# A change to a kernel

A Trainium2 kernel in raw Bass. Each change is traced through the code before it is run; then its result is given, and at the end why.

## The inputs

From the reference program:

~~~python
D_MODEL = 1024
BATCH = 1
SEQ = 512
DEPTH = 2
N_MIXERS = 2
CONV_CH = D_MODEL
CONV_KERNEL = 31
GMLP_CHUNK = 128
GMLP_GROUPS = 8
GMLP_DFF = 2 * D_MODEL
GMLP_HALF = GMLP_DFF // 2
GMLP_GROUP_CH = GMLP_HALF // GMLP_GROUPS
FFN_HIDDEN = 2816
FFN_CONV = 3
DEEPNORM_ALPHA = (2.0 * DEPTH) ** 0.25
DEEPNORM_BETA = (8.0 * DEPTH) ** -0.25
LN_EPS = 1e-5
N_CONV_LAYERS = (DEPTH + 1) // 2
N_GMLP_LAYERS = DEPTH // 2
kernel_name = "hybrid_conformer_gmlp_deepnorm"
_drawn_inputs = setup_inputs
def setup_inputs(seed: int = 0) -> dict:
    key = jax.random.key(seed)
    ks = iter(jax.random.split(key, 32))
    def nrm(shape, std):
        return jax.random.normal(next(ks), shape, jnp.float32) * std
    def xavier_out(shape):
        fan_in, fan_out = shape[-2], shape[-1]
        return nrm(shape, DEEPNORM_BETA * (2.0 / (fan_in + fan_out)) ** 0.5)
    na, nb, d = N_CONV_LAYERS, N_GMLP_LAYERS, D_MODEL
    inp = {}
    inp["x"] = nrm((BATCH, SEQ, d), 1.0)
    inp["conv_w_in"] = nrm((na, d, 2 * CONV_CH), d ** -0.5)
    inp["conv_b_in"] = nrm((na, 2 * CONV_CH), 0.02)
    inp["conv_w_dw"] = nrm((na, CONV_KERNEL, CONV_CH), CONV_KERNEL ** -0.5)
    inp["conv_b_dw"] = nrm((na, CONV_CH), 0.02)
    inp["conv_ln_g"] = 1.0 + nrm((na, CONV_CH), 0.05)
    inp["conv_ln_b"] = nrm((na, CONV_CH), 0.02)
    inp["conv_w_out"] = xavier_out((na, CONV_CH, d))
    inp["conv_b_out"] = nrm((na, d), 0.02)
    inp["gmlp_w_in"] = nrm((nb, d, GMLP_DFF), d ** -0.5)
    inp["gmlp_b_in"] = nrm((nb, GMLP_DFF), 0.02)
    inp["gmlp_ln_g"] = 1.0 + nrm((nb, GMLP_HALF), 0.05)
    inp["gmlp_ln_b"] = nrm((nb, GMLP_HALF), 0.02)
    inp["gmlp_w_s"] = nrm((nb, GMLP_GROUPS, GMLP_CHUNK, GMLP_CHUNK), 0.5 * GMLP_CHUNK ** -0.5)
    inp["gmlp_b_s"] = 1.0 + nrm((nb, GMLP_GROUPS, GMLP_CHUNK), 0.1)
    inp["gmlp_w_out"] = xavier_out((nb, GMLP_HALF, d))
    inp["gmlp_b_out"] = nrm((nb, d), 0.02)
    inp["ffn_w_up"] = nrm((DEPTH, d, 2 * FFN_HIDDEN), d ** -0.5)
    inp["ffn_b_up"] = nrm((DEPTH, 2 * FFN_HIDDEN), 0.02)
    inp["ffn_w_dw"] = nrm((DEPTH, FFN_CONV, 2 * FFN_HIDDEN), FFN_CONV ** -0.5)
    inp["ffn_b_dw"] = nrm((DEPTH, 2 * FFN_HIDDEN), 0.02)
    inp["ffn_w_down"] = xavier_out((DEPTH, FFN_HIDDEN, d))
    inp["ffn_b_down"] = nrm((DEPTH, d), 0.02)
    inp["norm1_g"] = 1.0 + nrm((DEPTH, d), 0.05)
    inp["norm1_b"] = nrm((DEPTH, d), 0.02)
    inp["norm2_g"] = 1.0 + nrm((DEPTH, d), 0.05)
    inp["norm2_b"] = nrm((DEPTH, d), 0.02)
    return inp
def setup_inputs(seed=0):
    import zlib
    import numpy as np
    out = dict(_drawn_inputs(seed))
    spreads = {}
    factors = {'conv_b_in': 8.0,
     'conv_b_dw': 6.127,
     'conv_ln_g': 4.127,
     'conv_ln_b': 8.0,
     'conv_b_out': 4.019,
     'gmlp_b_in': 8.0,
     'gmlp_ln_g': 8.0,
     'gmlp_ln_b': 42.643,
     'gmlp_b_out': 4.05,
     'ffn_b_up': 5.427,
     'ffn_b_dw': 5.555,
     'ffn_b_down': 2.798,
     'gmlp_b_s': 2.877}
    for name, (base, spread) in spreads.items():
        noise = np.random.default_rng([zlib.crc32(name.encode()), seed]).standard_normal(out[name].shape)
        drawn = base * np.exp(spread * noise) if base else spread * noise
        out[name] = __import__('jax').numpy.asarray(drawn.astype(out[name].dtype))
    for name, factor in factors.items():
        out[name] = (out[name] * factor).astype(out[name].dtype)
    return out
~~~

## The kernel

This version passes the check below. Parts that the changes do not touch are left out, as marked.

~~~python
import concourse.bass as bass
from concourse import mybir
P = 128
D = 1024
SEQ = 512
DEPTH = 2
NT = SEQ // P
KD = D // P
HID = 2816
KH = HID // P
KQ = KH // 2
HALF = 512
# ... lines 13 to 19 left out
UNIT = 1024
# ... lines 21 to 38 left out
LEAD = 3
FIRST = 2
SLICE = 2
# ... lines 42 to 63 left out
BY_DMA = range(LEAD + 2, U_CONV_OUT + 2)
LO_DMAS = [[LEAD + 2], [LEAD + 3], [LEAD + 4]] + [[u, u + 1] for u in range(LEAD + 5, U_CONV_OUT, 2)] + [[U_CONV_OUT], [U_CONV_OUT + 1]]
LO_DMA = {u: d for d in LO_DMAS for u in d}
HCOLS = SEQ // 2
HALVES = [slice(0, HCOLS), slice(HCOLS, SEQ)]
# ... lines 69 to 72 left out
HQ = SEQ // 2
S_FROM, S_TO = 2, 10
NS = S_TO - S_FROM
T_SLOTS = (0, 1, 3, 6)
S_ROWS, TF_ROWS, TH_ROWS = slice(0, 2), slice(2, 6), slice(6, 10)
CHUNKS = (slice(0, S_TO // 2), slice(S_TO // 2, S_TO))
# ... lines 79 to 98 left out
def build_trunk(nc, x_tm_d, x_fm_d, weights_d, params_d, rows_d, spatial_d, out_d):
# ... lines 100 to 129 left out
    xh = place("xh", [P, KD, SEQ], f32r)
    xl = place("xl", [P, KD, SEQ], f32r)
# ... lines 132 to 149 left out
    made = place("made", [P, 8, KQ, HQ], f32, h0)
    parts = place("parts", [P, 8, KQ, HQ], f32r, h0)
    def slot_of(tile, i):
        return tile[:, i, :, :]
    a11, a21, a12, a22 = [slot_of(made, i) for i in (2, 4, 5, 7)]
    a11h, a11l, a12h, a12l = [slot_of(parts, i) for i in (1, 0, 6, 3)]
    n5, n5h, n5l = slot_of(made, 4), slot_of(parts, 1), slot_of(parts, 4)
    s2, s2h, s2l = slot_of(made, 2), slot_of(parts, 6), slot_of(parts, 3)
    s4, s4h, s4l = slot_of(made, 5), slot_of(parts, 0), slot_of(parts, 5)
    v7, v7h, v7l = slot_of(made, 2), slot_of(parts, 1), slot_of(parts, 2)
    a22h, a22l = slot_of(parts, 6), slot_of(parts, 7)
    sum4h, sum4l, v2h, v2l = [parts[:, i, S_ROWS, :].rearrange("p k n -> p (k n)") for i in T_SLOTS]
# ... lines 162 to 168 stand in the diff
    p165 = [place(f"p165_{t}", [P, HALF], f32, h0 + o) for t, o in enumerate((33792, 35840))]
    at[0] = h0 + 8 * quarter
    assert at[0] <= nc.sbuf_usable_end, (at[0], nc.sbuf_usable_end)
    hend = at[0]
    at[0] = h0
    CW = PAD + SEQ
    xraw = place("xraw", [P, KD, SEQ], f32)
    glu = place("glu", [P, 2, CW], f32)
    gluh = place("gluh", [P, 2, CW], f32r)
    glul = place("glul", [P, 2, CW], f32r)
    sig = place("sig", [P, SEQ], f32)
# ... lines 180 to 197 left out
    bh = place("bh", [P, UNIT], f32r, h0 + T_SLOTS[0] * slot_size + row2)
    bl = place("bl", [P, UNIT], f32r, h0 + T_SLOTS[1] * slot_size + row2)
    scaled_up = place("scaled_up", [P, D], f32, h0 + T_SLOTS[2] * slot_size + row2)
    squares_up = place("squares_up", [P, D], f32, h0 + T_SLOTS[3] * slot_size + row2)
# ... lines 202 to 215 left out
    ps = nc.alloc_psum_tensor("ps", [P, 8, 512], f32)
    sem = nc.alloc_semaphore
# ... lines 218 to 235 left out
    x_hi = sem("x_hi")
    x_lo = sem("x_lo")
# ... lines 238 to 272 left out
    g_in = sem("g_in")
    v_in = sem("v_in")
    tap = sem("tap")
    LATER = FTAPS - 1
    PAD_TAPS = 2 * 2 * LATER
    tapb_ok = sem("tapb_ok")
    t_sum = sem("t_sum")
    t_hi = sem("t_hi")
    t_lo = sem("t_lo")
    s_sum = sem("s_sum")
    s_hi = sem("s_hi")
    s_lo = sem("s_lo")
# ... lines 285 to 292 stand in the diff
    h_lo = sem("h_lo")
    w_copied = [sem(f"w_copied{i}") for i in range(KQ)]
    w_sum = [sem(f"w_sum{j}") for j in range(AHEAD)]
    a_sum = sem("a_sum")
    s4_sum = sem("s4_sum")
    v7_sum = sem("v7_sum")
    a_hi = sem("a_hi")
    a_lo = sem("a_lo")
    p3_end = sem("p3_end")
    u_ok = sem("u_ok")
    q_ok = sem("q_ok")
    q_add = sem("q_add")
# ... lines 305 to 325 left out
    XC = X0 + 2 * KD
    XN = [XC + 2 * NT * (n + 1) for n in range(3)]
# ... lines 328 to 336 left out
    B0 = [0, 0, 4, 4]
    B1 = [4, 4, 0, 0]
    def split_at(u):
# ... lines 340 to 345 left out
        if u >= LATE:
            k = slice(2 * (u - LATE), 2 * (u - LATE) + 2)
            return xh[:, k, :].rearrange("p k n -> p (k n)"), xl[:, k, :].rearrange("p k n -> p (k n)")
# ... lines 349 to 378 left out
    def strassen_pair(u):
        for layer in range(DEPTH):
            i, c = divmod(u - U_UP[layer], 4)
            if S_FROM <= i < S_TO and c >= 2:
                return layer * NS + i - S_FROM, c
# ... lines 384 to 386 left out
    def quarter_of(x, k, t):
        return x[:, 4 * k:4 * k + 4, t * HQ:(t + 1) * HQ]
    def group(g):
        return slice(g * GROUP, min((g + 1) * GROUP, KQ))
    def products_at(n):
        return B0[n], B0[n] + 2, B1[n], B1[n] + 2, B0[n], B0[n] + 2, B1[n] + 2
# ... lines 393 to 403 left out
        for layer in range(DEPTH):
# ... lines 405 to 414 left out
    def _(eng):
# ... lines 416 to 423 left out
        for k in range(KD):
            if k % SLICE == 0:
                cols = slice(k * P, (k + SLICE) * P)
                eng.dma_start(raw[:, 0:FIRST, cols], weights_d[0:FIRST, :, cols].rearrange("o p n -> p o n")
# ... lines 428 to 462 left out
    def _(eng):
# ... lines 464 to 477 left out
        eng.affine_select(out=ident[:, :], in_=ident[:, :], compare_op=ALU.not_equal, fill=1.0, base=0,
                          pattern=[[-1, P]], channel_multiplier=1).then_inc(const_ok, 1)
# ... lines 480 to 490 left out
        def add_last(h, first, last):
            j = KD - 1
            for i in range(first, last):
# ... lines 494 to 498 left out
        def diagonals(j, first, last):
            n = last - first
            c = j * TAPS + PE_FROM[j] + first
            for dst, src, o in ((diagh, par, C_CDW_W), (diagl, dwl, 0)):
                w = src[:, o + c:o + c + n].rearrange("p (n o) -> p n o", o=1).broadcast_to([P, n, P])
                ins = eng.affine_select(out=dst[:, first:last, :], in_=w, compare_op=ALU.is_equal, fill=0.0,
# ... lines 505 to 509 left out
        eng.affine_select(out=diagf[1][:, 0:n, :], in_=w, compare_op=ALU.is_equal, fill=0.0,
                          base=0, pattern=[[0, n], [-1, P]], channel_multiplier=1).then_inc(diag_p, 1)
# ... lines 512 to 517 left out
        lo(LEAD + 2)
        add_products(0, range(4, 6))
        lo(LEAD + 3)
# ... lines 521 to 523 left out
        for j in range(1, KD):
            if j < KD - 1:
                lo(2 * j + LEAD + 1 if j > 1 else LEAD + 4)
# ... lines 527 to 542 left out
        first, second = slice(0, HALF), slice(HALF, UNIT)
# ... lines 544 to 548 left out
        def summed_weights(layer):
# ... lines 550 to 561 left out
            for step in range(5 * KQ):
# ... lines 563 to 567 left out
                if phase == 0:
                    eng.wait_ge(w_copied[i], 16 * 3 * (layer + 1))
                    issue(i, to[i, :, first], w2[i, :, first], ALU.add)
                    issue(i, to[KQ + i, :, second], w2[i, :, second], ALU.add)
                elif phase == 1:
                    issue(i, to[i, :, second], to[i, :, first])
# ... lines 574 to 581 left out
        def fourth_sum(to, i):
            return to[2 * KQ + i // 2, :, second if i % 2 else first]
        def up_sums(layer):
            eng.wait_ge(x_lo, XN[2 * layer])
# ... lines 586 to 592 left out
        eng.affine_select(out=wsraw[:, :, :], in_=wsraw[:, :, :], compare_op=ALU.is_ge, fill=0.0,
                          base=0, pattern=[[0, GROUPS], [1, P]], channel_multiplier=-1).then_inc(ws_m, 1)
# ... lines 595 to 604 left out
        eng.tensor_scalar(veps[:, t:t + 1], sqs[:, t:t + 1], 1.0 / D, eps_gap, ALU.mult, ALU.subtract).then_inc(eps_ok, 1)
        root(k, t, 1)
    @block.scalar
    def _(eng):
        def his(units):
            for u in units:
                if u < UNITS:
                    wait_split(eng, u)
                    eng.wait_ge(raw_in[u % RAW], loads_of(u % RAW) + u // RAW * 16)
                    eng.activation(split_at(u)[0], raw[:, u % RAW, :], ACT.Copy).then_inc(w_hi, 1)
                    if u in BY_DMA:
                        eng.activation(split_at(u)[1], raw[:, u % RAW, :], ACT.Copy, scale=-1.0).then_inc(w_neg, 1)
# ... lines 617 to 625 left out
        for k in range(KD):
            if k % SLICE == 0:
                s = k // SLICE
                eng.wait_ge(first_in[s], 16)
                ins = eng.activation(slice_of(wh, s), slice_of(raw, s), ACT.Copy)
                ins.then_inc(first_hi, 1) if k + SLICE < KD else ins.then_inc(w_hi, FIRST)
            eng.wait_ge(xfm_in[k], 16)
            eng.activation(xh[:, k, :], xraw[:, k, :], ACT.Copy).then_inc(x_hi, 1)
        his(range(FIRST, LEAD + 1))
        eng.wait_ge(par_in, 16)
        eng.wait_ge(const_ok, 3)
        def diagonals(j, taps):
            for q in taps:
                c = j * TAPS + PE_FROM[j] + q
                w = par[:, C_CDW_W + c:C_CDW_W + c + 1]
                if j < KD - 1:
                    if j > 2 and q < PE_TAPS[j - 2]:
                        eng.wait_ge(dw_pe, j - 2)
                    last = eng.activation(diagf[j % 2][:, q, :], ident[:, :], ACT.Copy, scale=w)
                else:
                    eng.wait_ge(dw_ok, 2)
                    eng.activation(diagh[:, q, :], ident[:, :], ACT.Copy, scale=w)
                    last = eng.activation(diagl[:, q, :], ident[:, :], ACT.Copy, scale=dwl[:, c:c + 1])
                diag_left[j] -= 1
                if diag_left[j] == 0:
                    last.then_inc(diag, 1)
        def begun(j, k, bank):
# ... lines 653 to 655 left out
            eng.activation(ps[:, bank, :], glu[:, j % 2, k:k + SEQ], ACT.Copy, scale=par[:, c:c + 1]).then_inc(own_ok, 1)
        def products(j, first, last):
            for i in range(first, last):
# ... lines 659 to 669 left out
                eng.activation(dst, glu[:, j % 2, k:k + SEQ], ACT.Copy, scale=par[:, c:c + 1]).then_inc(gp_prod, 1)
        def last_products(h, first, last):
            j = KD - 1
            for i in range(first, last):
# ... lines 674 to 687 left out
                eng.activation(dst, glu[:, j % 2, k:k + HCOLS], ACT.Copy, scale=par[:, c:c + 1]).then_inc(gp_prod, 1)
        def ct_out(j):
            eng.wait_ge(ct_pe, j + 1)
            eng.activation(ctm[:, :, j * P:(j + 1) * P],
                           ps[:, CT, :].rearrange("p (t n) -> p t n", t=NT), ACT.Copy).then_inc(ct_ok, 1)
        def last_ct_out(h):
            eng.wait_ge(ct_stat, h + 1)
            eng.activation(ctm[:, h * HT:(h + 1) * HT, D - P:D],
                           ps[:, CT, HALVES[h]].rearrange("p (t n) -> p t n", t=HT), ACT.Copy).then_inc(ct_ok, 1)
# ... lines 697 to 710 left out
        his([LEAD + 1, LEAD + 2])
        products(0, 4, 5)
        his([LEAD + 3])
# ... lines 714 to 716 left out
        his([LEAD + 4])
        for j in range(1, CHAINED):
# ... lines 719 to 724 left out
            if j == 2:
                eng.wait_ge(bo1_in, 16)
                eng.activation(brow[:, :], brow[:, :], ACT.Copy, scale=1.0 / ALPHA).then_inc(bo1_ok, 1)
# ... lines 728 to 733 left out
            his([2 * j + LEAD + 3])
            products(j, GP_TAPS[j] - 1, GP_TAPS[j])
            if j + 1 < CHAINED:
                his([2 * j + LEAD + 4])
# ... lines 738 to 752 left out
        eng.activation(gluh[:, 1, PAD:CW], glu[:, 1, PAD:CW], ACT.Copy).then_inc(glu_hi, 1)
# ... lines 754 to 757 left out
        his([U_CONV_OUT + 1])
        ct_out(KD - 2)
        last_products(1, 4, LAST_GP[1])
        his([U_CONV_OUT + 2])
        last_ct_out(0)
        ahead = {3: U_CONV_OUT + 3, 11: U_CONV_OUT + 4, 13: U_CONV_OUT + 5, 15: U_CONV_OUT + 6}
        for i in range(2 * KD):
            h, k = divmod(i, KD)
            eng.wait_ge(zt, i + 1)
            if i >= 2:
                eng.wait_ge(x_lo, X0 + i - 1)
# ... lines 769 to 771 left out
            eng.activation(xh[:, k, HALVES[h]], slb[:, i % 2, HALVES[h]], ACT.Copy).then_inc(x_hi, 1)
            if i == 6:
                last_ct_out(1)
            if i in ahead:
                his([ahead[i]])
        his(range(U_CONV_OUT + 7, U_UP0 + 2))
        eng.wait_ge(res0_ok, 16 * NT)
        row(brow[:, :], R_BO2, bo_in)
        def squared(n, t):
            eng.wait_ge(mean_ok, n * NT + t + 1)
            eng.activation(squares_at[n][:, :], res[:, t, :], ACT.Square, bias=negm[:, t:t + 1],
                           accum_out=sqs[:, t:t + 1]).then_inc(sq_ok, 1)
        def block_hi(n, t, q):
# ... lines 785 to 790 stand in the diff
                    block_hi(n, t - 1, 0)
                squared(n, t)
                if n < 3:
                    if t > 0:
# ... lines 795 to 800 stand in the diff
        def ffn_up(layer, u0, bank0):
            first_tap = PAD_TAPS * (layer + 1) + 2 * LATER * KH * layer
            slot0 = IN_RING.index(u0 + RING) % RING
            if layer == 0:
                eng.wait_ge(tapb_ok, 2)
            other = 4 - bank0
            x_bank, y_bank = ps[:, bank0 + 3, 0:HQ], ps[:, bank0 + 2, 0:HQ]
            z_second = ps[:, other + 1, 0:HQ]
            two, three = [(slot0 + c) % RING for c in (2, 3)]
            raw2, raw3 = [(u0 + c) % RAW for c in (2, 3)]
            m0 = layer * NS - S_FROM
            pads = ((gpad, g_in), (vpad, v_in))
            in_banks = (ps[:, other + 2, :], ps[:, other + 3, :])
            in_sbuf = (gacc[:, :], vacc[:, :])
            def ahead(i, c):
                slot, part = (slot0 + c + LEAD) % RING, (u0 + c + LEAD) % RAW
                eng.wait_ge(w_used, i * 4 + (u0 + c + LEAD - RING + 1))
                eng.wait_ge(raw_in[part], i * 16 + loads_of(part) + 16 * ((u0 + c + LEAD) // RAW))
                eng.activation(wh[:, slot, :], raw[:, part, :], ACT.Copy).then_inc(w_hi, 1)
# ... lines 820 to 839 left out
            def high(i, q):
                eng.wait_ge(pr, i * 2 + (q + layer * KH + 1))
                h, f = ((a11h, a11), (a12h, a12))[q]
                eng.activation(h[:, bass.ds(i, 1), :], f[:, bass.ds(i, 1), :], ACT.Copy).then_inc(h_hi, 1)
            def regular(i, split, accs, last=False):
                for q in range(2):
                    split(2 * q)
                    started(i, q, 0, accs)
                    split(2 * q + 1)
                    started(i, q, 1, accs)
                    gate(i, q, accs)
                if last:
                    for q in range(2):
                        high(i, q)
            def kept(v, t, bank):
                eng.activation(held[v][t], bank, ACT.Copy).then_inc(snap, 1)
            def second(i):
                eng.wait_ge(raw_in[raw3], i * 16 + loads_of(raw3) + 16 * ((u0 + 3) // RAW))
                eng.activation(v2h, raw[:, raw3, HALF:UNIT], ACT.Copy).then_inc(w_hi, 1)
            def token_parts(js):
                for j in js:
                    eng.wait_ge(t_sum, T_SUMS * layer + T_ENDS[j])
                    eng.activation(t_h[j], t_f[j], ACT.Copy).then_inc(t_hi, 1)
            def strassen(i, more, between=None):
                eng.wait_ge(w_used, i * 4 + u0)
                eng.wait_ge(s_sum, i * 4 + (4 * m0 + 2))
                eng.activation(wh[:, three, :], raw[:, raw3, :], ACT.Copy).then_inc(s_hi, 1)
                eng.wait_ge(s_sum, i * 4 + (4 * m0 + 3))
                eng.activation(sum2h[:, :], raw[:, raw2, 0:HALF], ACT.Copy).then_inc(s_hi, 1)
                eng.wait_ge(s_sum, i * 4 + (4 * m0 + 4))
                eng.activation(sum4h, raw[:, raw2, HALF:UNIT], ACT.Copy).then_inc(s_hi, 1)
                started(i, 0, 0, in_banks)
                if between:
                    between()
                ahead(i, 1)
                started(i, 0, 1, in_banks)
                eng.wait_ge(st_pe, i * 5 + (5 * m0 + 1))
                kept(0, 0, x_bank)
                gate(i, 0, in_banks)
                ahead(i, 2)
                eng.wait_ge(st_pe, i * 5 + (5 * m0 + 2))
                kept(1, 1, y_bank)
                eng.wait_ge(st_pe, i * 5 + (5 * m0 + 3))
                kept(0, 1, x_bank)
                ahead(i, 3)
                eng.wait_ge(st_pe, i * 5 + (5 * m0 + 4))
                kept(1, 0, z_second)
                if more:
                    second(i + 1)
                products_read(i, 1)
                for v, (buf, signal) in enumerate(pads):
                    eng.wait_ge(st_rd, i * 4 + (4 * m0 + 2 * v + 2))
                    eng.activation(in_banks[v], buf[:, FPAD:], ACT.Identity, scale=par[:, bass.ds(newest_at(i, 1, v), 1)],
                                   bias=par[:, bass.ds(column(i, 1, v) + C_FDW_B, 1)]).then_inc(signal, 1)
                gate(i, 1, in_banks)
            def first_strassen(c):
                ahead(S_FROM - 1, c)
                if c == 0:
                    eng.wait_ge(bo_in, 16 * (2 * layer + 1))
# ... lines 899 to 905 stand in the diff
                    eng.wait_ge(pr, 2 * S_TO + layer * KH)
                if c in (1, 3):
# ... lines 908 to 916 stand in the diff
            regular(KQ - 1, highs, in_sbuf, True)
        def ffn_down(layer, n, u0, rows):
            def hi_of(to, of, g):
                eng.activation(to[:, group(g), :], of[:, group(g), :], ACT.Copy).then_inc(a_hi, 1)
            for i in range(3 * KQ):
                his([u0 + LEAD + i])
                if i == ROWS_AT:
                    rows()
                if i == KQ:
                    eng.wait_ge(c_rd, READS * layer + R_P1 + 2)
                    eng.activation(p16[:, :, :], ps[:, B0[n]:B0[n] + 2, :], ACT.Copy).then_inc(u_ok, 1)
# ... lines 928 to 945 left out
            if n == 3:
                eng.wait_ge(norm_in, 32 * 4)
                eng.wait_ge(q_ok, 4 * DEPTH)
                eng.activation(ps[:, GROW_BANK:GROW_BANK + 2, :], grow[:, :].rearrange("p (b n) -> p b n", b=2),
                               ACT.Copy).then_inc(grow_ok, 1)
            his([u0 + 3 * KQ + 3])
            if n == 3:
                his([u0 + 3 * KQ + 4, u0 + 3 * KQ + 5])
            squared(n, 0)
            if n < 3:
                his([u0 + 3 * KQ + 4])
            eng.wait_ge(sq_ok, n * NT + 1)
            squared(n, 1)
            if n < 3:
                his([u0 + 3 * KQ + 5])
                his([U_GV, U_GV + 1])
                block_hi(n, 0, 0)
                block_hi(n, 0, 1)
                his([U_GV + 2, U_GV + 3])
# ... lines 965 to 999 left out
        for h in range(2):
            for t in range(NT):
                eng.wait_ge(v_ev, h * NT + t + 1)
                eng.activation(vtm[:, t, h * HALF:(h + 1) * HALF], vtm[:, t, h * HALF:(h + 1) * HALF], ACT.Gelu).then_inc(v_gelu, 1)
                if h == 0:
                    his([U_GV + 4 + t])
            if h == 0:
                row(glb[:, :], R_GLB, gm_in)
                his(range(U_GU, U_GU + LEAD))
        his([U_GU + LEAD])
        eng.wait_ge(ws_m, 1)
        eng.activation(wsp[:, :, 0, :], wsraw[:, :, :], ACT.Copy).then_inc(ws_hi, 1)
# ... lines 1012 to 1014 left out
        for j in range(KD - 1):
            gelu_u(j)
            his([U_GU + 4 + j])
            if j < NT:
                eng.wait_ge(v_n, j + 1)
                eng.activation(vh[:, j, :], vtm[:, j, :], ACT.Copy).then_inc(v_hi, 1)
        eng.wait_ge(res_ok, NT)
        row(brow[:, :], R_BO4, bo_in)
        for g in range(GROUPS):
# ... lines 1024 to 1026 left out
            eng.activation(xh[:, g, :], uu[:, g, :], ACT.Copy).then_inc(us_hi, 1)
            if g == 0:
                gelu_u(KD - 1)
            if g == 1:
                his([U_GOUT + 3])
            if g % 2 and g >= 3:
                his([U_GOUT + 4 + (g - 3) // 2])
        his(range(U_GOUT + 7, U_UP1 + 2))
# ... lines 1035 to 1038 left out
    def _(eng):
        def los(units):
            for u in units:
                if u < UNITS:
# ... lines 1043 to 1045 left out
                    eng.tensor_tensor(l, raw[:, u % RAW, :], h.bitcast(f32), ALU.subtract).then_inc(w_lo, 1)
# ... lines 1047 to 1054 left out
        for k in range(KD):
            if k % SLICE == 0:
# ... lines 1057 to 1061 left out
                ins = eng.tensor_tensor(slice_of(wl, s), slice_of(raw, s), slice_of(wh, s).bitcast(f32), ALU.subtract)
                ins.then_inc(first_lo, 1) if k + SLICE < KD else ins.then_inc(w_lo, FIRST)
            eng.wait_ge(x_hi, k + 1)
            eng.tensor_tensor(xl[:, k, :], xraw[:, k, :], xh[:, k, :].bitcast(f32), ALU.subtract).then_inc(x_lo, 1)
# ... lines 1066 to 1068 left out
        eng.tensor_tensor(dwl[:, :], par[:, C_CDW_W:C_CDW_W + KD * TAPS], dwh[:, :].bitcast(f32), ALU.subtract).then_inc(dw_ok, 1)
# ... lines 1070 to 1075 left out
        def gated_low(j):
            eng.wait_ge(glu_hi, j + 2 - KD)
            eng.tensor_tensor(glul[:, j % 2, PAD:CW], glu[:, j % 2, PAD:CW], gluh[:, j % 2, PAD:CW].bitcast(f32),
                              ALU.subtract).then_inc(glu_lo, 1)
# ... lines 1080 to 1102 left out
        los([LEAD])
        n = None
        begun_of = {(0, SUMS[0]): 1, (0, CHAIN[0]): 2, (CHAINED, SIXTH[0]): CHAINED + 2, (CHAINED, SIXTH[1]): CHAINED + 3}
        for j in range(CHAINED + 1):
            chain = chain_of(j)
            for i, (k, bank) in enumerate(chain):
                c = C_CDW_W + j * TAPS + k
                if j == 0 and i == UNIT_4_AT:
                    los([LEAD + 1])
# ... lines 1112 to 1134 left out
        for bank in SIXTH:
# ... lines 1136 to 1141 left out
        eng.scalar_tensor_tensor(out=cbuf[:, j % 2, :], in0=gsum[:, j % 2, :], scalar=par[:, c:c + 1],
                                 in1=ps[:, CHAIN[j % 2], :], op0=ALU.add, op1=ALU.add).then_inc(conv_c, 1)
        def stats_of(h, part, first, last):
            for t in range(h * HT, (h + 1) * HT):
                stat(eng.bn_stats(stats[:, t, part, :], ctm[:, t, first:last]))
# ... lines 1147 to 1164 left out
        def normalized(h, part):
            for t in range(h * HT, (h + 1) * HT):
                c = ctm[:, t, ZC_PARTS[part] * P:ZC_PARTS[part + 1] * P]
                eng.tensor_scalar(c, c, mv[:, t, 0:1], rstd[:, t:t + 1], ALU.subtract, ALU.mult).then_inc(zc, 1)
        def own_taps(h):
# ... lines 1170 to 1183 left out
            half = gsum[:, j % 2, HALVES[h]]
            for part in own:
                n = stat(eng.tensor_tensor(half, part, half, ALU.add))
# ... lines 1187 to 1201 left out
        for i in range(2 * KD):
            h, k = divmod(i, KD)
            eng.wait_ge(x_hi, X0 + i + 1)
            eng.tensor_tensor(xl[:, k, HALVES[h]], slb[:, i % 2, HALVES[h]], xh[:, k, HALVES[h]].bitcast(f32),
                              ALU.subtract).then_inc(x_lo, 1)
# ... lines 1207 to 1225 left out
        def half_sum(n, t, h):
            r = res[:, t, h * HALF:(h + 1) * HALF]
            bank = (B1 if h else B0)[n] + t
# ... lines 1229 to 1239 left out
        def second_half(n, t, u_end):
# ... lines 1241 to 1255 left out
            last = n == 3 and t == NT - 1
            for c in ((slice(0, HALF), slice(HALF, D)) if last else (slice(0, D),)):
                eng.scalar_tensor_tensor(out=res[:, t, c], in0=scaled_at[n][:, c], scalar=rstd[:, t:t + 1], in1=brow_n[:, c],
                                         op0=ALU.mult, op1=ALU.add).then_inc(x_ok, 1)
        def block_lo(n, t):
            for q in range(2):
                eng.wait_ge(x_hi, XC + n * 2 * NT + 2 * t + q + 1)
                eng.tensor_tensor(xl[:, 4 * q:4 * q + 4, t * P:(t + 1) * P],
                                  ps[:, B0[n] + 2 * (t % 2) + q, :].rearrange("p (k n) -> p k n", k=4),
                                  xh[:, 4 * q:4 * q + 4, t * P:(t + 1) * P].bitcast(f32), ALU.subtract).then_inc(x_lo, 1)
# ... lines 1266 to 1277 left out
        def low_row(layer, q):
            eng.wait_ge(h_hi, KH * layer + KH - 1 + q)
            h, l, f = ((a11h, a11l, a11), (a12h, a12l, a12))[q]
            row = slice(KQ - 1, KQ)
            eng.tensor_tensor(l[:, row, :], f[:, row, :], h[:, row, :].bitcast(f32), ALU.subtract).then_inc(h_lo, 1)
        def low_rows(layer, k):
            rows = CHUNKS[k]
            eng.wait_ge(h_hi, layer * KH + S_TO * (k + 1))
            for l, f, h in ((a11l, a11, a11h), (a12l, a12, a12h)):
                eng.tensor_tensor(l[:, rows, :], f[:, rows, :], h[:, rows, :].bitcast(f32), ALU.subtract).then_inc(h_lo, S_TO // 2)
        def second_difference(layer, first, last, done):
            eng.wait_ge(a_sum, 2 * KQ * layer + done)
            rows = slice(first, last)
            eng.tensor_tensor(s2[:, rows, :], n5[:, rows, :], a11[:, rows, :], ALU.subtract).then_inc(a_sum, last - first)
        def ffn_up(layer, u0, bank0):
            slot0 = IN_RING.index(u0 + RING) % RING
            first_tap = PAD_TAPS * (layer + 1) + 2 * LATER * KH * layer
            eng.wait_ge(x_ok, (2 * layer + 1) * NT)
            eng.memset(gpad[:, 0:FPAD], 0.0).then_inc(tap, PAD_TAPS // 2)
# ... lines 1297 to 1302 stand in the diff
            raw2, raw3 = [(u0 + c) % RAW for c in (2, 3)]
            m0 = layer * NS - S_FROM
            pads = ((gpad, g_in), (vpad, v_in))
            in_banks = (ps[:, other + 2, :], ps[:, other + 3, :])
            in_sbuf = (gacc[:, :], vacc[:, :])
            def ahead(i, c):
                slot, part = (slot0 + c + LEAD) % RING, (u0 + c + LEAD) % RAW
                eng.wait_ge(w_hi, i * 4 + (u0 + c + LEAD + 1))
                eng.tensor_tensor(wl[:, slot, :], raw[:, part, :], wh[:, slot, :].bitcast(f32), ALU.subtract).then_inc(w_lo, 1)
            def taps(i, q, v, accs):
                buf, signal = pads[v]
# ... lines 1314 to 1321 left out
            def product(i, q, accs):
                eng.wait_ge(tap, i * 4 * LATER + (first_tap + 2 * LATER * q + 2 * LATER))
                eng.wait_ge(gs, i * 2 + (q + layer * KH + 1))
                both = made[:, 2:5:2, bass.ds(i, 1), :] if q == 0 else made[:, 5:8:2, bass.ds(i, 1), :]
                eng.tensor_tensor(both.rearrange("p s o n -> p s (o n)"), gacc[:, :].rearrange("p (s n) -> p s n", s=2),
                                  accs[1].rearrange("p (s n) -> p s n", s=2), ALU.mult).then_inc(pr, 1)
            def difference(i):
                eng.wait_ge(pr, i * 2 + (layer * KH + 2))
                eng.tensor_tensor(n5[:, bass.ds(i, 1), :], a21[:, bass.ds(i, 1), :], a22[:, bass.ds(i, 1), :],
                                  ALU.subtract).then_inc(a_sum, 1)
            def regular(i, split, accs):
                for q in range(2):
                    split(2 * q)
                    taps(i, q, 0, accs)
                    split(2 * q + 1)
                    taps(i, q, 1, accs)
                    product(i, q, accs)
                difference(i)
# ... lines 1340 to 1343 left out
                                         op0=ALU.add, op1=ALU.add).then_inc(st_rd, 1)
            def second(i):
                eng.wait_ge(w_hi, i * 4 + (u0 + 4))
                eng.tensor_tensor(v2l, raw[:, raw3, HALF:UNIT], v2h.bitcast(f32), ALU.subtract).then_inc(w_lo, 1)
            a, b = raw[:, raw2, :], raw[:, raw3, :]
            q11, q12, q21, q22 = a[:, 0:HALF], a[:, HALF:UNIT], b[:, 0:HALF], b[:, HALF:UNIT]
            def first_sums(i):
                eng.wait_ge(w_lo, i * 4 + (u0 + 4 - len(BY_DMA)))
                eng.tensor_tensor(q22, q21, q22, ALU.add).then_inc(s_sum, 1)
                eng.tensor_tensor(q21, q11, q21, ALU.subtract).then_inc(s_sum, 1)
            def second_sums(i):
                eng.wait_ge(s_sum, i * 4 + (4 * m0 + 2))
# ... lines 1356 to 1373 stand in the diff
                    eng.wait_ge(t_hi, 4 * layer + n + 1)
                    eng.tensor_tensor(t_l[j], t_f[j], t_h[j].bitcast(f32), ALU.subtract).then_inc(t_lo, 1)
            def strassen(i, more, between=None):
                for n, (l, f, h) in enumerate(((wl[:, three, :], b, wh[:, three, :]), (sum2l[:, :], q11, sum2h[:, :]), (sum4l, q12, sum4h))):
                    eng.wait_ge(s_hi, i * 3 + (3 * m0 + n + 1))
                    eng.tensor_tensor(l, f, h.bitcast(f32), ALU.subtract).then_inc(s_lo, 1)
                taps(i, 0, 0, in_banks)
                if between:
                    between()
                ahead(i, 1)
                taps(i, 0, 1, in_banks)
                product(i, 0, in_banks)
                ahead(i, 2)
                eng.wait_ge(w_used, i * 4 + (u0 + 3))
                eng.wait_ge(snap, i * 4 + (4 * m0 + 1))
                block(i, 0, 0, z_first)
                ahead(i, 3)
                if more:
                    second(i + 1)
                eng.wait_ge(st_pe, i * 5 + (5 * m0 + 5))
                eng.wait_ge(snap, i * 4 + (4 * m0 + 3))
                block(i, 0, 1, y_bank)
                if more:
                    first_sums(i + 1)
                eng.wait_ge(w_used, i * 4 + (u0 + 4))
                eng.wait_ge(snap, i * 4 + (4 * m0 + 4))
                block(i, 1, 1, x_bank)
                block(i, 1, 0, x_bank)
                if more:
                    second_sums(i + 1)
                taps(i, 1, 0, in_banks)
                taps(i, 1, 1, in_banks)
                product(i, 1, in_banks)
                difference(i)
# ... lines 1408 to 1427 stand in the diff
            def last_tiles(c):
                ahead(KQ - 1, c)
                if c == 2:
                    low_rows(layer, 0)
            regular(KQ - 1, last_tiles, in_sbuf)
        def mean_of(n, t):
            eng.tensor_scalar(negm[:, t:t + 1], sums[:, t, 0:1], sums[:, t, 1:2], -1.0 / D, ALU.add, ALU.mult).then_inc(mean_ok, 1)
        def scaled_of(n, t, c):
            if n < 3:
                return scaled_at[n][:, c]
            b = LAST_SCALED[t]
            return ps[:, b:b + 2, :].rearrange("p b n -> p (b n)")[:, c]
        def centred(n, t):
# ... lines 1441 to 1451 left out
            eng.scalar_tensor_tensor(out=scaled_of(n, t, slice(0, D)), in0=res[:, t, :], scalar=negm[:, t:t + 1], in1=g,
                                     op0=ALU.add, op1=ALU.mult).then_inc(nrm, 1)
        def normed(n, t):
            eng.wait_ge(nrm, n * NT + t + 1)
            eng.wait_ge(rstd_ok, ROOTS + n * NT + t + 1 + (NT if n >= 2 else 0))
            last = n == 3 and t == NT - 1
            for c in ((slice(0, HALF), slice(HALF, D)) if last else (slice(0, D),)):
                eng.scalar_tensor_tensor(out=res[:, t, c], in0=scaled_of(n, t, c), scalar=rstd[:, t:t + 1], in1=brow_n[:, c],
                                         op0=ALU.mult, op1=ALU.add).then_inc(x_ok, 1)
        def ffn_down(layer, n, u0):
# ... lines 1462 to 1470 left out
            def shared_sum(t):
                r12, r22 = res[:, t, HALF:D], res[:, NT // 2 + t, HALF:D]
                r21 = res[:, NT // 2 + t, 0:HALF]
                for r, part, op in ((r12, p165[t][:, :], ALU.subtract), (r22, p165[t][:, :], ALU.subtract), (r21, p16[:, t, :], ALU.add)):
                    eng.scalar_tensor_tensor(out=r, in0=r, scalar=ALPHA, in1=part, op0=ALU.mult, op1=op).then_inc(q_add, 1)
            def lo_of_part(to, of, high, g, at):
                eng.wait_ge(a_hi, at + 1)
                eng.tensor_tensor(to[:, group(g), :], of[:, group(g), :], high[:, group(g), :].bitcast(f32),
                                  ALU.subtract).then_inc(a_lo, 1)
            for i in range(3 * KQ):
# ... lines 1481 to 1495 left out
                if i == 3 * KQ - 1:
                    if n == 3:
                        los([u0 + LEAD + i])
# ... lines 1499 to 1506 left out
                if n < 3 or i < 3 * KQ - 1:
                    los([u0 + LEAD + i])
                else:
                    los([u0 + LEAD + i + 1])
# ... lines 1511 to 1514 left out
                if i == 2 * KQ:
                    eng.wait_ge(w_used, u0 + 2 * KQ)
                    eng.wait_ge(u_ok, layer + 1)
                    for t in range(NT // 2):
                        eng.tensor_tensor(p16[:, t, :], ps[:, p6 + t, :], p16[:, t, :], ALU.add).then_inc(q_ok, 1)
                        eng.wait_ge(q_ok, 4 * layer + 2 * t + 1)
                        eng.tensor_tensor(p165[t][:, :], p16[:, t, :], ps[:, p5 + t, :], ALU.subtract).then_inc(q_ok, 1)
# ... lines 1522 to 1547 left out
            if n == 3:
# ... lines 1549 to 1570 left out
                eng.tensor_scalar(gap, shift, negm[:, NT - 1:NT], None, ALU.subtract).then_inc(last_v, 1)
                eng.wait_ge(last_v, 3)
                eng.scalar_tensor_tensor(out=eps_gap, in0=gap, scalar=gap, in1=eps_half, op0=ALU.mult,
                                         op1=ALU.subtract).then_inc(last_v, 1)
# ... lines 1575 to 1609 left out
        for h in range(2):
            for t in range(NT):
# ... lines 1612 to 1615 left out
                cols = slice(h * HALF, (h + 1) * HALF)
                eng.tensor_tensor(vtm[:, t, cols], ps[:, 4 - 4 * h + t, :], gvrow[:, cols], ALU.add).then_inc(v_ev, 1)
                if h == 0:
                    los([U_GV + 4 + t])
                if t >= 1:
                    eng.wait_ge(v_gelu, h * NT + t)
                    stat(eng.bn_stats(stats[:, t - 1, h, :], vtm[:, t - 1, cols]))
            eng.wait_ge(v_gelu, (h + 1) * NT)
            n = stat(eng.bn_stats(stats[:, NT - 1, h, :], vtm[:, NT - 1, cols]))
# ... lines 1625 to 1628 left out
        los([U_GU + LEAD])
# ... lines 1630 to 1633 left out
        for t in range(NT):
            eng.wait_ge(var_ok, ROOTS + t + 1)
            k = stat(eng.scalar_tensor_tensor(out=vtm[:, t, :], in0=vtm[:, t, :], scalar=mv[:, t, 0:1], in1=glg[:, :],
                                              op0=ALU.subtract, op1=ALU.mult))
# ... lines 1638 to 1643 left out
            eng.tensor_tensor(vl[:, t, :], vtm[:, t, :], vh[:, t, :].bitcast(f32), ALU.subtract).then_inc(v_lo, 1)
            if t == 0:
                eng.wait_ge(ws_hi, 1)
                eng.tensor_tensor(wsp[:, :, 1, :], wsraw[:, :, :], wsp[:, :, 0, :].bitcast(f32), ALU.subtract).then_inc(ws_lo, 1)
# ... lines 1648 to 1664 left out
        for g in range(GROUPS):
            eng.wait_ge(us_hi, g + 1)
            eng.tensor_tensor(xl[:, g, :], uu[:, g, :], xh[:, g, :].bitcast(f32), ALU.subtract).then_inc(us_lo, 1)
# ... lines 1668 to 1679 left out
    def _(eng):
        def up(w, bank, cols=slice(0, SEQ), tiles=range(KD)):
            w_h, w_l = w
            for k in tiles:
                a, b = w_h[:, k * P:(k + 1) * P], w_l[:, k * P:(k + 1) * P]
                eng.matmul(ps[:, bank, cols], a, xh[:, k, cols], start=(k == 0), stop=False)
                eng.matmul(ps[:, bank, cols], a, xl[:, k, cols], start=False, stop=False)
                mm = eng.matmul(ps[:, bank, cols], b, xh[:, k, cols], start=False, stop=(k == KD - 1))
            return mm
        def down(u, c, t, bank, st_h, st_l, k, first, last):
# ... lines 1690 to 1692 left out
            eng.matmul(ps[:, bank + t, :], s_h, w_h, start=first, stop=False)
            eng.matmul(ps[:, bank + t, :], s_h, w_l, start=False, stop=False)
            return eng.matmul(ps[:, bank + t, :], s_l, w_h, start=False, stop=last)
        def down_by_k(u0, n, bank, st_h, st_l, k0, kn, before=None):
# ... lines 1697 to 1705 left out
        def down_by_block(u0, n, bank, st_h, st_l, k0, kn, after, before=None):
# ... lines 1707 to 1725 left out
        def first_units():
            for k in range(KD):
                s, cols = k // SLICE, slice(k * P, (k + 1) * P)
# ... lines 1729 to 1734 left out
                for u in range(FIRST):
                    eng.matmul(ps[:, u, :], wh[:, u, cols], xh[:, k, :], start=(k == 0), stop=False)
# ... lines 1737 to 1741 left out
                for u in range(FIRST):
                    eng.matmul(ps[:, u, :], wl[:, u, cols], xh[:, k, :], start=False, stop=False)
                eng.wait_ge(x_lo, k + 1)
                for u in range(FIRST):
                    mm = eng.matmul(ps[:, u, :], wh[:, u, cols], xl[:, k, :], start=False, stop=(k == KD - 1))
# ... lines 1747 to 1811 left out
            if k in ZC_PARTS:
                eng.wait_ge(zc, HT * (h * (len(ZC_PARTS) - 1) + ZC_PARTS.index(k) + 1))
            if i >= 2:
                eng.wait_ge(sl, i - 1)
            for t in range(HT):
                mm = eng.transpose(ps[:, FM[i % 2], t * P:(t + 1) * P], ctm[:, h * HT + t, k * P:(k + 1) * P], ident[:, :])
            mm.then_inc(zt, 1)
        last_taps(0, {11: lambda: to_tm(KD - 2)})
        last_taps(1, {3: lambda: last_to_tm(0), 15: lambda: to_fm(0), 17: lambda: to_fm(1)})
        def block_fm(n, t):
            eng.wait_ge(x_ok, n * NT + t + 1)
# ... lines 1823 to 1828 stand in the diff
                    mm = eng.transpose(ps[:, B0[n] + 2 * (t % 2) + q, k * P:(k + 1) * P],
                                       res[:, t, (4 * q + k) * P:(4 * q + k + 1) * P], ident[:, :])
                mm.then_inc(xt, 1)
        def after(n):
            def f(t):
                if t > 0 and n < 3:
                    block_fm(n, t - 1)
            return f
        def wait_x(n, t):
            eng.wait_ge(x_lo, XC + n * 2 * NT + 2 * (t + 1))
        def made_at(i):
            if i + 2 == KD:
# ... lines 1841 to 1844 left out
        for i in range(2 * KD):
# ... lines 1846 to 1851 left out
            eng.wait_ge(x_lo, X0 + i + 1)
            for t in range(h * HT, (h + 1) * HT):
                mm = down(u, c, t, 0, xh, xl, k, k == 0, k == KD - 1)
# ... lines 1855 to 1858 left out
        down_by_block(U_CONV_OUT + 4, 4, 4, xh, xl, 0, KD, after(0))
        def ffn(layer, n, u_up, u_down):
            mid = SEQ // 2
            wait_x(n - 1, 1)
            for c in range(3):
# ... lines 1864 to 1866 left out
                up(split_at(u_up + c), B1[n - 1] + c, slice(0, mid))
            wait_x(n - 1, NT - 1)
            for c in range(4):
                eng.wait_ge(*lo_of(u_up + c))
                up(split_at(u_up + c), B1[n - 1] + c, slice(mid if c < 3 else 0, SEQ)).then_inc(w_used, 1)
            slot0 = IN_RING.index(u_up + RING) % RING
            bank0, other = B1[n - 1], B0[n - 1]
            x_bank, y_bank = ps[:, bank0 + 3, 0:HQ], ps[:, bank0 + 2, 0:HQ]
            z_first, z_second = ps[:, other, 0:HQ], ps[:, other + 1, 0:HQ]
            m0 = layer * NS - S_FROM
            two, three = [(slot0 + c) % RING for c in (2, 3)]
            b11, b21, b22 = [[quarter_of(x, k, t) for x in (xh, xl)] for k, t in ((0, 0), (1, 0), (1, 1))]
            b_t = [(t_h[j], t_l[j]) for j in range(4)]
            first, second = slice(0, HALF), slice(HALF, UNIT)
# ... lines 1881 to 1892 left out
            def strassen_units(i, begins=False):
                eng.wait_ge(w_lo, i * 4 + (u_up + 3 - len(BY_DMA)))
                eng.wait_ge(v_in, i * 2 + KH * layer)
                part(x_bank, wh[:, two, first], wl[:, two, first], b11, True).then_inc(st_pe, 1)
                part(z_first, wh[:, two, second], wl[:, two, second], b21, True).then_inc(w_used, 1)
# ... lines 1898 to 1910 left out
                part(y_bank, sum4h, sum4l, b22, False).then_inc(st_pe, 1)
                eng.wait_ge(snap, i * 4 + (4 * m0 + 3))
                part(x_bank, wh[:, three, first], wl[:, three, first], b_t[2], False).then_inc(w_used, 1)
            with eng.Fori(1, S_FROM) as i:
                for c in range(4):
                    regular_unit(i, c)
            for c in range(2):
                regular_unit(S_FROM, c)
            strassen_units(S_FROM, True)
            with eng.Fori(S_FROM + 1, S_TO) as i:
# ... lines 1921 to 1927 left out
            def product(u, c, bank, h, l, i, first, last):
                w_h, w_l = split_at(u)
                cols = slice(c * HALF, (c + 1) * HALF)
                for t in range(NT // 2):
                    s_h, s_l = h[:, i, t * P:(t + 1) * P], l[:, i, t * P:(t + 1) * P]
                    eng.matmul(ps[:, bank + t, :], s_h, w_h[:, cols], start=first, stop=False)
                    eng.matmul(ps[:, bank + t, :], s_h, w_l[:, cols], start=False, stop=False)
                    mm = eng.matmul(ps[:, bank + t, :], s_l, w_h[:, cols], start=False, stop=last)
# ... lines 1936 to 1963 left out
            def fourth(i, tiles):
                u = u_down + 3 * KQ + i // 2
                h, l = split_at(u)
                cols = slice(i % 2 * HALF, (i % 2 + 1) * HALF)
# ... lines 1968 to 1970 left out
                for t in tiles:
                    s_h, s_l = a22h[:, i, t * P:(t + 1) * P], a22l[:, i, t * P:(t + 1) * P]
                    eng.matmul(ps[:, p4 + t, :], s_h, h[:, cols], start=(i == 0), stop=False)
                    eng.matmul(ps[:, p4 + t, :], s_h, l[:, cols], start=False, stop=False)
                    mm = eng.matmul(ps[:, p4 + t, :], s_l, h[:, cols], start=False, stop=(i == KQ - 1))
# ... lines 1976 to 2003 left out
        down_by_block(U_GV, 4, 4, xh, xl, 0, KD, last_block, lambda t: wait_x(1, t))
        down_by_k(U_GV + 4, 4, 0, xh, xl, 0, KD)
# ... lines 2006 to 2033 left out
        down_by_k(U_GOUT, 4, 4, xh, xl, 0, KD, gated)
        down_by_block(U_GOUT + 4, 4, 0, xh, xl, 0, KD, after(2))
        ffn(1, 3, U_UP1, U_DOWN1)
    block.__exit__(None, None, None)
def kernel(**inputs):
# ... lines 2039 to 2046 left out
    def interleaved(first, second):
        return np.stack([up_units(first), up_units(second)], 1).reshape(-1, P, UNIT)
    cin, gin = a["conv_w_in"][0], a["gmlp_w_in"][0]
    units = [interleaved(cin[:, D:], cin[:, :D]), down_units(a["conv_w_out"][0])]
    for layer in range(DEPTH):
# ... lines 2052 to 2086 left out
~~~

## The check

Each version is built for the chip and then run in the instruction-level simulator with its race detector on. The run must end, and the outputs must be finite and agree with the reference within bounds. A version can fail by a data race, a semaphore race, a deadlock, NaN or inf, wrong values, a read of memory that it has not written, or a refusal by the build. The simulator fills memory that was never written with NaN and refuses most reads of bytes that still belong to an earlier tile.

## Change 1, to the kernel above

~~~diff
--- before.py
+++ after.py
@@ -162,7 +162,7 @@
     t_f = [made[:, i, TF_ROWS, :] for i in T_SLOTS]
     t_l = [parts[:, i, TF_ROWS, :] for i in T_SLOTS]
     t_h = [parts[:, i, TH_ROWS, :] for i in T_SLOTS]
-    t_part = [made[:, i, TH_ROWS, :] for i in T_SLOTS]
+    x_f = [made[:, i, TH_ROWS, :] for i in T_SLOTS[2:]]
     (g_first, g_second), (v_first, v_second) = [[made[:, i, KQ - 1, :] for i in pair] for pair in (T_SLOTS[:2], T_SLOTS[2:])]
     held = ((g_first, g_second), (v_first, v_second))
     p16 = place("p16", [P, 2, HALF], f32, s0 + 8192)
@@ -285,8 +285,9 @@
     st_pe = sem("st_pe")
     snap = sem("snap")
     st_rd = sem("st_rd")
-    T_SUMS = 10
-    T_ENDS = (3, 5, 10, 7)
+    x_kept = sem("x_kept")
+    T_SUMS = 6
+    T_ENDS = (2, 4, 6, 5)
     gs = sem("gs")
     pr = sem("pr")
     h_hi = sem("h_hi")
@@ -785,6 +786,10 @@
             eng.wait_ge(xt, 2 * (n * NT + t) + q + 1)
             eng.activation(xh[:, 4 * q:4 * q + 4, t * P:(t + 1) * P],
                            ps[:, B0[n] + 2 * (t % 2) + q, :].rearrange("p (k n) -> p k n", k=4), ACT.Copy).then_inc(x_hi, 1)
+        def block_kept(n, t, q):
+            eng.wait_ge(x_lo, XC + n * 2 * NT + 2 * t + q + 1)
+            eng.activation(x_f[q][:, :, t * P:(t + 1) * P],
+                           ps[:, B0[n] + 2 * (t % 2) + q, :].rearrange("p (k n) -> p k n", k=4), ACT.Copy).then_inc(x_kept, 1)
         def norm(n):
             for t in range(NT):
                 if n < 3 and t > 0:
@@ -795,6 +800,9 @@
                         block_hi(n, t - 1, 1)
                     if t in (0, 2):
                         his([EARLY[n] + 2 + t // 2])
+                    if 0 < t <= NT // 2:
+                        block_kept(n, t - 1, 0)
+                        block_kept(n, t - 1, 1)
             if n < 3:
                 block_hi(n, NT - 1, 0)
                 block_hi(n, NT - 1, 1)
@@ -899,7 +907,6 @@
                     eng.activation(brow[:, :], brow[:, :], ACT.Copy, scale=1.0 / ALPHA).then_inc(br_ok, 1)
                 if c == 3:
                     second(S_FROM)
-                    token_parts((0, 1))
             def highs(c):
                 ahead(KQ - 1, c)
                 if c == 1:
@@ -908,9 +915,15 @@
                     rows = CHUNKS[c // 2]
                     for h, f in ((a11h, a11), (a12h, a12)):
                         eng.activation(h[:, rows, :], f[:, rows, :], ACT.Copy).then_inc(h_hi, S_TO // 2)
-            regular(0, lambda c: his([u0 + c + LEAD] if c else []), in_banks)
+            def first_tiles(c):
+                if c:
+                    his([u0 + c + LEAD])
+                if c == 3:
+                    token_parts((3, 2))
+            token_parts((0, 1))
+            regular(0, first_tiles, in_banks)
             regular(S_FROM - 1, first_strassen, in_banks)
-            strassen(S_FROM, True, lambda: token_parts((3, 2)))
+            strassen(S_FROM, True)
             with eng.Fori(S_FROM + 1, S_TO - 1) as i:
                 strassen(i, True)
             strassen(S_TO - 1, False)
@@ -1297,6 +1310,18 @@
             eng.memset(vpad[:, 0:FPAD], 0.0).then_inc(tap, PAD_TAPS // 2)
             eng.wait_ge(tap, first_tap)
             other = 4 - bank0
+            half = NT // 2
+            eng.wait_ge(x_kept, NT * (layer + 1))
+            for j, q, f, needs in ((0, 0, x_f[0], 0), (1, 1, t_f[0], 2)):
+                for t in range(half):
+                    cols = slice(t * P, (t + 1) * P)
+                    if needs:
+                        eng.wait_ge(t_sum, T_SUMS * layer + t + 1)
+                    eng.tensor_tensor(t_f[j][:, :, cols], ps[:, other + 2 * t + q, :].rearrange("p (k n) -> p k n", k=4),
+                                      f[:, :, cols], ALU.subtract).then_inc(t_sum, 1)
+            eng.wait_ge(t_sum, T_SUMS * layer + 4)
+            eng.tensor_tensor(t_f[3], x_f[1], t_f[1], ALU.subtract).then_inc(t_sum, 1)
+            eng.tensor_tensor(t_f[2], t_f[1], x_f[0], ALU.subtract).then_inc(t_sum, 1)
             x_bank, y_bank = ps[:, bank0 + 3, 0:HQ], ps[:, bank0 + 2, 0:HQ]
             z_first = ps[:, other, 0:HQ]
             two, three = [(slot0 + c) % RING for c in (2, 3)]
@@ -1356,18 +1381,6 @@
                 eng.tensor_tensor(q11, q22, q11, ALU.subtract).then_inc(s_sum, 1)
                 eng.wait_ge(s_sum, i * 4 + (4 * m0 + 3))
                 eng.tensor_tensor(q12, q12, q11, ALU.subtract).then_inc(s_sum, 1)
-            b11, b21, b12, b22 = [[quarter_of(x, k, t).bitcast(f32) for x in (xh, xl)] for k, t in ((0, 0), (1, 0), (0, 1), (1, 1))]
-            token_sums = ((t_f[0], b12[0], b11[0], ALU.subtract, 0), (t_part[0], b12[1], b11[1], ALU.subtract, 0),
-                          (t_f[0], t_f[0], t_part[0], ALU.add, 2),
-                          (t_f[1], b22[0], t_f[0], ALU.subtract, 3), (t_f[1], t_f[1], b22[1], ALU.add, 4),
-                          (t_f[3], b21[0], t_f[1], ALU.subtract, 5), (t_f[3], t_f[3], b21[1], ALU.add, 6),
-                          (t_f[2], b22[0], b12[0], ALU.subtract, 0), (t_part[2], b22[1], b12[1], ALU.subtract, 0),
-                          (t_f[2], t_f[2], t_part[2], ALU.add, 9))
-            def token_sum(first, last):
-                for out, a, b, op, needs in token_sums[first:last]:
-                    if needs:
-                        eng.wait_ge(t_sum, T_SUMS * layer + needs)
-                    eng.tensor_tensor(out, a, b, op).then_inc(t_sum, 1)
             def token_parts(ns):
                 for n in ns:
                     j = (0, 1, 3, 2)[n]
@@ -1408,20 +1421,18 @@
             def first_strassen(c):
                 ahead(S_FROM - 1, c)
                 if c == 0:
-                    token_sum(8, 10)
+                    token_parts((3,))
                 if c == 3:
                     second(S_FROM)
                     first_sums(S_FROM)
                     second_sums(S_FROM)
-                    token_parts((0, 1))
             def first_tiles(c):
                 if c:
                     los([u0 + c + LEAD])
-                token_sum(2 * c, 2 * c + 2)
-            eng.wait_ge(x_lo, XN[2 * layer])
+                    token_parts((c - 1,))
             regular(0, first_tiles, in_banks)
             regular(S_FROM - 1, first_strassen, in_banks)
-            strassen(S_FROM, True, lambda: token_parts((2, 3)))
+            strassen(S_FROM, True)
             with eng.Fori(S_FROM + 1, S_TO - 1) as i:
                 strassen(i, True)
             strassen(S_TO - 1, False)
@@ -1823,6 +1834,8 @@
             for q in range(2):
                 if t >= 2:
                     eng.wait_ge(x_lo, XC + n * 2 * NT + 2 * (t - 2) + q + 1)
+                    if n != 1:
+                        eng.wait_ge(x_kept, n // 2 * NT + 2 * (t - 2) + q + 1)
                 elif t == 0 and q == 0:
                     eng.wait_ge(mean_ok, n * NT + 1)
                 for k in range(4):
~~~

### Trace

1. The diff by hunk.
   - `t_part` goes and `x_f` comes: `made` slots 3 and 6, rows 6 to 9.
   - `x_kept` is added; `T_SUMS` becomes 6 and `T_ENDS` (2, 4, 6, 5).
   - ScalarE gets `block_kept` (banks `B0[n] + 2*(t%2) + q` into `x_f[q]`), called in `norm` at t = 1 and 2.
   - ScalarE `token_parts` moves: (0, 1) before tile 0, (3, 2) to c = 3 of tile 0.
   - VectorE `ffn_up` starts with six sums, four of them from banks `other` to `other + 3`.
   - `token_sums` and VectorE's wait on `x_lo` go. VectorE `token_parts` moves to tile 0, c = 1 to 3, and to c = 0 of the next `regular` call.
   - TensorE's `block_fm` waits on `x_kept` at t >= 2, unless n = 1.

2. Algebra. `x_f[0]` keeps q = 0 of tiles 0 and 1, which is b11; `x_f[1]` keeps q = 1, which is b21. When VectorE reads bank `other + 2*t + q`, does it hold tile 2 + t? `block_fm` puts tile 2 at `B0+0, B0+1` and tile 3 at `B0+2, B0+3`, and `other = 4 - bank0` equals `B0[n-1]`: 0 for layer 0, 4 for layer 1. So the banks hold b12 (q = 0) and b22 (q = 1). `t_f[0]` = b12 - b11, `t_f[1]` = b22 - `t_f[0]` and `t_f[3]` = b21 - `t_f[1]`, as before. `t_f[2]` = `t_f[1]` - b11 = b22 - b12 + b11 - b11 = b22 - b12, also as before, with only an extra fp32 rounding. Values agree.

3. Counts. Increments are 1, 2 (`t_f[0]`, columns 0 and 1), 3, 4 (`t_f[1]`), 5 (`t_f[3]`), 6 (`t_f[2]`). `T_ENDS[j]` is 2, 4, 6, 5 for j = 0, 1, 2, 3, which matches. Layer 1 starts at 6 and `T_SUMS * layer` is 6. The second group waits for `t + 1`, the completion of `t_f[0]` in those same columns. Sums 5 and 6 wait for 4. The Trainium skill's VectorE page says DRAIN does not make a same-engine read after write safe; these waits supply the order.

4. Aliasing. `made` and `parts` are both placed at `h0`, so `x_f[0]` is the bytes of `t_h[2]` and `x_f[1]` those of `t_h[3]`. Can ScalarE overwrite them too early? `t_h[3]` is written after `t_sum` 5, whose operation is the only reader of `x_f[1]`. `t_h[2]` waits for 6, the last reader of `x_f[0]`. `t_l[j]` overwrites `t_f[j]` in place. For j = 0 it comes after `wait_ge(t_sum, T_SUMS * layer + 4)` and after its own wait on `t_hi`, which follows ScalarE's copy, so the readers of `t_f[0]` are complete. For j = 1 VectorE's readers are sums 5 and 6; before it VectorE's `product` waits for `tap`, raised by VectorE's own taps issued after those sums, so they are complete, and its own wait on `t_hi` covers ScalarE's copy. These close.

5. PSUM reuse. ScalarE's `started(0, 0, 0, in_banks)` may write `other + 2`. Could VectorE still be reading it? `token_parts((0, 1))` now stands before `regular(0, ...)` and waits for `t_sum` 2 and then 4. Four is the last PSUM-reading sum, so all bank reads are complete. TensorE's regular units write `B1[n-1] + c`, the other four banks. Its `z_first` write at the first Strassen tile follows `eng.wait_ge(v_in, ...)` and far later work. No collision.

6. Bank order within the norm. `block_kept(n, t, q)` waits for `x_lo` count `XC + n*2*NT + 2*t + q + 1`, the completion of `block_lo` for that tile and q, so VectorE has left the bank. TensorE overwrites the bank for tile t + 2 only after `x_kept` reaches `n // 2 * NT + 2 * (t - 2) + q + 1`: 1, 2, 3, 4 for n = 0 and 5, 6, 7, 8 for n = 2. The issue order of `block_kept` is (0,0), (0,1), (1,0), (1,1), the same numbering. At n = 1 ScalarE's `ffn_down` shows only `block_hi` calls in its visible part, and TensorE skips the wait. `after(n)` excludes n = 3.

7. The removed VectorE wait. `x_lo` is incremented by VectorE itself, so `XN` could be met only if its last `block_lo` preceded that point. Each `block_lo` waits for `x_hi`, which follows `xt`, so tiles 2 and 3 are in PSUM and ScalarE's reads of them are finished before the first new sum. The kept data is covered by `wait_ge(x_kept, NT * (layer + 1))`: 4, then 8.

8. Earlier owners of the bytes. Row size is 1024 bytes and `slot_size` by shape 11264. `scaled_up` and `squares_up` are 4096 bytes at `row2` of slots 3 and 6; with `row2` two rows they fill rows 2 to 5. `x_f` starts at row 6, so the norm's scratch and the kept copy do not meet. `t_f[2]` and `t_f[3]` do cover that scratch, after `wait_ge(x_ok, (2*layer+1)*NT)`. `bh`, `bl` sit under `t_f[0]` and `t_f[1]`; the old code already wrote `t_f[0]` at the head of tile 0, and the two hold the halves of one split unit. The convolution and gMLP buffers in slots 3 and 6 have placements left out; `block_kept` follows transposes that follow the out-projection's matmuls, which come after the consumers of those buffers.

9. Deadlock inside `norm`. At t = 1 ScalarE has issued both `block_hi` for tile 0 and `squared(n, 1)`, then waits for `block_lo(n, 0)`. TensorE has transposed tile 0 in `after` at tile 1. The cycle would need VectorE to place `block_lo(n, 0)` behind something needing `squared(n, 2)`. VectorE's norm loop is left out. TensorE's own old wait needs that low part before tile 2, which fits an early `block_lo` but does not prove it. This remains open.

10. Deadlock in `ffn_up`. ScalarE's first wait in `token_parts` is on VectorE sums whose kept inputs ScalarE already issued. At VectorE c = 1, 2 it waits for `t_hi` 1, 2, issued before tile 0. At c = 3, n = 2 selects j = 3 and needs `t_hi` 3, issued by ScalarE at its c = 3 after `his`, which `los` already required. ScalarE reaches c = 3 after `gate(0, 0)`, fed by taps VectorE issued earlier. The last part, n = 3 with j = 2, waits for 4, issued right after. The order (0, 1, 3, 2) matches on both sides. No cycle.

11. Operands. `x_f[q][:, :, t*P:(t+1)*P]` is [P, 4, 128], as is the rearranged bank. Each new sum has at most one PSUM tensor input, within the PSUM page's limit for VectorE. ScalarE reads PSUM and writes fp32 SBUF. Nothing grows in space.

12. Weighing. No certain fault is found. The riskiest new access is VectorE's read of banks `other` to `other + 3` against ScalarE's accumulator write, closed by `token_parts((0, 1))` before `regular(0, first_tiles, in_banks)`. Residual risks are a deadlock if the hidden norm order places `block_lo` late, and an unseen occupant of the `x_f` bytes. The forecast is a pass.

Verdict before the run: it passes the check (chance of passing: 82 in 100).

### Result

The version passed the check. It also gave the right result on a Trainium2 chip.

## Why change 1 passed

A near version failed with a data race:

~~~text
PsumBankConflict: PSUM bank conflict (core 0): Activation READ(ps) and the earlier DVE READ(ps) both use PSUM bank 0, partitions 0-31, and nothing orders them: the earlier instruction is DVE instruction #251 and engine Activation is only synchronized with DVE instructions through #249.
Prior Instruction I-3871 : DVE TensorTensor wait:S[x_hi]>=25 out=[dt.float32r@xl_64_set:[[4096, 128], [512, 4], [1, 128]]] in=[dt.float32@ps_set:[[4096, 128], [1, 512]], dt.float32@xh_63_set:[[4096, 128], [512, 4], [1, 128]]] op=AluOpType.subtract  update:S[x_lo]++1
[cut]
~~~

From that version to this one:

~~~diff
--- before.py
+++ after.py
@@ -788,4 +788,5 @@
                            ps[:, B0[n] + 2 * (t % 2) + q, :].rearrange("p (k n) -> p k n", k=4), ACT.Copy).then_inc(x_hi, 1)
         def block_kept(n, t, q):
+            eng.wait_ge(x_lo, XC + n * 2 * NT + 2 * t + q + 1)
             eng.activation(x_f[q][:, :, t * P:(t + 1) * P],
                            ps[:, B0[n] + 2 * (t % 2) + q, :].rearrange("p (k n) -> p k n", k=4), ACT.Copy).then_inc(x_kept, 1)
@@ -798,9 +799,9 @@
                     if t > 0:
                         block_hi(n, t - 1, 1)
+                    if t in (0, 2):
+                        his([EARLY[n] + 2 + t // 2])
                     if 0 < t <= NT // 2:
                         block_kept(n, t - 1, 0)
                         block_kept(n, t - 1, 1)
-                    if t in (0, 2):
-                        his([EARLY[n] + 2 + t // 2])
             if n < 3:
                 block_hi(n, NT - 1, 0)
~~~

The easiest place to break was the third reader of each transpose bank. VectorE's `block_lo` reads bank `B0[n] + 2 * (t % 2) + q` after `x_hi`, and the new ScalarE `block_kept` reads the same bank. The passing version puts `eng.wait_ge(x_lo, XC + n * 2 * NT + 2 * t + q + 1)` before that read, so VectorE's subtraction is complete.

The near version lacked this wait. Its message shows ScalarE reading bank 0 while VectorE's `TensorTensor`, waiting on `x_hi` at 25 and raising `x_lo`, read it too. ScalarE was ordered only through #249, while the instruction was #251. The message fits `block_lo(0, 0)` at q = 0 against `block_kept(0, 0, 0)`; the ScalarE instruction is not named, so that half is likely.

The rule comes from the PSUM page of the Trainium skill: two engines may not access one bank and quadrant together, reads against reads included. The message applies the same rule.

Before the change no `block_kept` existed, and `x_hi` ordered the two readers.

The other edges hold. TensorE waits for `x_kept` before reusing a bank, VectorE waits for `NT * (layer + 1)` before its sums, and ScalarE's `token_parts((0, 1))` waits for `t_sum` 2 and 4, past the last PSUM read.

The trace in hindsight. The forecast was right. Step 6 decided it: it quoted the `x_lo` wait and concluded that VectorE had left the bank, which is exactly what the near version lacked. Step 12 ranked another access, VectorE's sums against ScalarE's accumulator write, as the riskiest. Recounting gives `t_sum` ends 2, 4, 6, 5, `x_kept` 1 to 4 and 5 to 8, and a slot of 11264 bytes.

Steps 7, 8 and 9 leaned on left-out lines: VectorE's norm order, the value of `row2`, the uses of `bh` and `bl`, and earlier placements. The pass settles the deadlock doubt of step 9, and the simulator and chip results show no damage from the occupants doubted in step 8.

To carry over. When a change adds another engine's read of a PSUM bank, check that it is ordered after every other engine's earlier access to that bank and quadrant, reads included, and that every other engine's next access there, read or write, is ordered after the new read.
